# A change to a kernel

A Trainium2 kernel in Tile. Each change is traced through the code before it is run; then its result is given, and at the end why.

## The inputs

From the reference program:

~~~python
D_MODEL = 1024
BATCH = 1
SEQ = 1024
DEPTH = 1
DEC_BATCH = 1
DEC_SEQ = 64
PAST_LEN = 512
CHUNK = 64
RET_HEADS = 4
RET_DK = 128
RET_DV = 128
GLA_HEADS = 4
GLA_DK = 64
GLA_DV = 128
GLA_RANK = 16
GLA_TAU = 16.0
D_FF = 2816
CONV_W = 3
ROPE_BASE = 10000.0
EPS = 1e-6
RET_W = RET_HEADS * RET_DV
GLA_W = GLA_HEADS * GLA_DV
MIX_W = RET_W + GLA_W
IN_WIDTHS = (RET_HEADS * RET_DK, RET_HEADS * RET_DK, RET_W, RET_W,
             GLA_HEADS * GLA_DK, GLA_HEADS * GLA_DK, GLA_W, GLA_W, GLA_RANK)
D_IN = sum(IN_WIDTHS)
kernel_name = "hybrid_retention_gla_convffn_stream_step"
_drawn_inputs = setup_inputs
def setup_inputs(seed: int = 0) -> dict:
    key = jax.random.key(seed)
    ks = jax.random.split(key, 24)
    n = jax.random.normal
    f = jnp.float32
    return {
        "x_prompt": n(ks[0], (BATCH, SEQ, D_MODEL), f),
        "x_sample": n(ks[1], (DEC_BATCH, DEC_SEQ, D_MODEL), f),
        "c_prompt": n(ks[2], (BATCH, D_MODEL), f),
        "c_sample": n(ks[3], (DEC_BATCH, D_MODEL), f),
        "state_ret": 0.5 * n(ks[4], (DEPTH, DEC_BATCH, RET_HEADS, RET_DK, RET_DV), f),
        "state_gla": 0.5 * n(ks[5], (DEPTH, DEC_BATCH, GLA_HEADS, GLA_DK, GLA_DV), f),
        "cache_ffn_conv": n(ks[6], (DEPTH, DEC_BATCH, CONV_W - 1, D_FF), f),
        "w_ada": 0.3 * D_MODEL ** -0.5 * n(ks[7], (DEPTH, D_MODEL, 6 * D_MODEL), f),
        "b_ada": 0.02 * n(ks[8], (DEPTH, 6 * D_MODEL), f),
        "g_norm_mix": 1.0 + 0.05 * n(ks[9], (DEPTH, D_MODEL), f),
        "w_in": D_MODEL ** -0.5 * n(ks[10], (DEPTH, D_MODEL, D_IN), f),
        "w_a2": GLA_RANK ** -0.5 * n(ks[11], (DEPTH, GLA_RANK, GLA_HEADS * GLA_DK), f),
        "b_a2": 0.1 * n(ks[12], (DEPTH, GLA_HEADS * GLA_DK), f),
        "g_ret_norm": 1.0 + 0.05 * n(ks[13], (DEPTH, RET_W), f),
        "g_gla_norm": 1.0 + 0.05 * n(ks[14], (DEPTH, GLA_W), f),
        "w_out": MIX_W ** -0.5 * n(ks[15], (DEPTH, MIX_W, D_MODEL), f),
        "g_norm_ffn": 1.0 + 0.05 * n(ks[16], (DEPTH, D_MODEL), f),
        "w_ffn_in": D_MODEL ** -0.5 * n(ks[17], (DEPTH, D_MODEL, 2 * D_FF), f),
        "conv_w": 0.5 * n(ks[18], (DEPTH, CONV_W, D_FF), f),
        "conv_b": 0.02 * n(ks[19], (DEPTH, D_FF), f),
        "w_ffn_out": D_FF ** -0.5 * n(ks[20], (DEPTH, D_FF, D_MODEL), f),
        "g_final": 1.0 + 0.05 * n(ks[21], (D_MODEL,), f),
    }
def setup_inputs(seed=0):
    import zlib
    import numpy as np
    out = dict(_drawn_inputs(seed))
    spreads = {}
    factors = {'state_gla': 5.733,
     'cache_ffn_conv': 5.81,
     'g_ret_norm': 8.0,
     'g_gla_norm': 8.0,
     'conv_b': 34.574}
    for name, (base, spread) in spreads.items():
        noise = np.random.default_rng([zlib.crc32(name.encode()), seed]).standard_normal(out[name].shape)
        drawn = base * np.exp(spread * noise) if base else spread * noise
        out[name] = __import__('jax').numpy.asarray(drawn.astype(out[name].dtype))
    for name, factor in factors.items():
        out[name] = (out[name] * factor).astype(out[name].dtype)
    return out
~~~

## The kernel

This version passes the check below. Parts that the changes do not touch are left out, as marked.

~~~python
from contextlib import ExitStack
import numpy as np
import concourse.bass as bass
import concourse.tile as tile
from concourse import mybir
from concourse.masks import make_identity
from concourse._compat import with_exitstack
F32 = mybir.dt.float32
F32R = mybir.dt.float32r
I32 = mybir.dt.int32
AF = mybir.ActivationFunctionType
ALU = mybir.AluOpType
PSUM = bass.MemoryType.PSUM
P = 128
D = 1024
KD = D // P
SEQ = 1024
SMP = 64
CW = 384
NC3 = 3
WID = (384, 384, 320)
FF = 2816
NF = FF // P
EPS = 1e-6
RH = 4
DK = 128
GTAU = 16.0
PAST = 512
ROPE_BASE = 10000.0
LEVELS = (64, 32, 16, 8, 4, 2, 1)
FGROUPS = (2,) * 11
C_RQ, C_RK, C_RV, C_RG, C_GQ, C_GK, C_GV, C_GR, C_GA = (
    0, 512, 1024, 1536, 2048, 2304, 2560, 3072, 3584)
LOG_G = [float(np.log1p(-(2.0 ** (-5.0 - h)))) for h in range(RH)]
@with_exitstack
def stream_step_kernel(
    ctx, tc,
    x_prompt, x_sample, c_prompt, c_sample, state_ret, state_gla, cache_ffn_conv,
    w_ada, b_ada, g_norm_mix, w_in, w_a2, b_a2, g_ret_norm, g_gla_norm, w_out,
    g_norm_ffn, w_ffn_in, conv_w, conv_b, w_ffn_out, g_final,
    t_cos, t_sin, t_dec, t_xi, t_zeta, t_mask,
    y_prompt, y_sample, o_ret_p, o_gla_p, o_cache_p, o_ret_s, o_gla_s, o_cache_s,
):
    nc = tc.nc
    V, S, G, T = nc.vector, nc.scalar, nc.gpsimd, nc.tensor
    const = ctx.enter_context(tc.tile_pool(name="const", bufs=1))
    wp = ctx.enter_context(tc.tile_pool(name="wp", bufs=3))
    actp = ctx.enter_context(tc.tile_pool(name="actp", bufs=48))
    small = ctx.enter_context(tc.tile_pool(name="small", bufs=4))
    mxg = ctx.enter_context(tc.tile_pool(name="mxg", bufs=12))
    ps_mm = ctx.enter_context(tc.tile_pool(name="ps_mm", bufs=3, space=PSUM))
    ps_sc = ctx.enter_context(tc.tile_pool(name="ps_sc", bufs=2, space=PSUM))
    ps_o = ctx.enter_context(tc.tile_pool(name="ps_o", bufs=2, space=PSUM))
    ps_st = ctx.enter_context(tc.tile_pool(name="ps_st", bufs=1, space=PSUM))
    def bank(pool=ps_mm, tag="mm"):
        return pool.tile([P, 512], F32, tag=tag, name=tag)
    ident = const.tile([P, P], F32, name="ident")
    make_identity(nc, ident)
    ones = const.tile([P, 1], F32, name="ones")
    G.memset(ones, 1.0)
    zeros = const.tile([P, 64], F32, name="zeros")
    G.memset(zeros, 0.0)
    def rows(ap):
        return ap.rearrange("(k p) -> k p", p=P)
    def wload(src, nk, ncol):
        raw = wp.tile([P, nk, ncol], F32, tag="raw", name="raw", bufs=3)
        nc.sync.dma_start(out=raw, in_=src.rearrange("(k p) c -> p k c", p=P))
        return raw
    def wsplit(raw, nk, ncol):
        hi = wp.tile([P, nk, ncol], F32R, tag="hi", name="hi", bufs=3)
        lo = wp.tile([P, nk, ncol], F32R, tag="lo", name="lo", bufs=3)
        S.copy(out=hi, in_=raw)
        V.tensor_tensor(out=lo, in0=raw, in1=hi.bitcast(F32), op=ALU.subtract)
        return hi, lo
    def weights(src, nk, ncol):
        return wsplit(wload(src, nk, ncol), nk, ncol)
    def mm3(out, trip):
        n = len(trip)
        for i, (sh, sl, mh, ml) in enumerate(trip):
            T.matmul(out, sh, mh, start=(i == 0), stop=False)
            T.matmul(out, sh, ml, start=False, stop=False)
            T.matmul(out, sl, mh, start=False, stop=(i == n - 1))
    def act_pair():
        return (actp.tile([P, CW], F32R, tag="act", name="act_hi"),
                actp.tile([P, CW], F32R, tag="act", name="act_lo"))
    def rsqrt(v, n, tag):
        ii = small.tile([P, n], I32, tag=tag + "i", name=tag + "i", bufs=2)
        V.tensor_scalar(out=ii, in0=v.bitcast(I32), scalar1=1, scalar2=None,
                        op0=ALU.logical_shift_right)
        jj = small.tile([P, n], I32, tag=tag + "j", name=tag + "j", bufs=2)
        V.tensor_scalar(out=jj, in0=ii, scalar1=-1, scalar2=0x5F3759DF,
                        op0=ALU.mult, op1=ALU.add)
        r = jj.bitcast(F32)
        for it in range(3):
            a = small.tile([P, n], F32, tag=f"{tag}a", name=tag + "a", bufs=2)
            V.scalar_tensor_tensor(out=a, in0=v, scalar=-0.5, in1=r, op0=ALU.mult, op1=ALU.mult)
            V.tensor_tensor(out=a, in0=a, in1=r, op=ALU.mult)
            r2 = small.tile([P, n], F32, tag=f"{tag}r", name=tag + "r", bufs=3)
            V.scalar_tensor_tensor(out=r2, in0=a, scalar=1.5, in1=r, op0=ALU.add, op1=ALU.mult)
            r = r2
        return r
    NV1 = 92
    v1r = const.tile([NV1, P], F32, name="v1r")
    off = {}
    at = 0
    for name, src, n in (("cp", c_prompt[0], 8), ("cs", c_sample[0], 8), ("bada", b_ada[0], 48),
                         ("gmix", g_norm_mix[0], 8), ("gret", g_ret_norm[0], 4),
                         ("ggla", g_gla_norm[0], 4), ("gffn", g_norm_ffn[0], 8),
                         ("ba2", b_a2[0], 2)):
        nc.scalar.dma_start(out=v1r[at:at + n, :], in_=rows(src))
        off[name] = at
        at += n
    NV1 = at
    v1 = const.tile([P, NV1], F32, name="v1")
    pv = bank(ps_st, "st")
    T.transpose(out=pv[:, 0:NV1], in_=v1r[0:NV1, :], identity=ident[0:NV1, 0:NV1])
    V.tensor_copy(out=v1, in_=pv[:, 0:NV1])
    def vec(name, i=0, n=1):
        return v1[:, off[name] + i:off[name] + i + n]
    csil = const.tile([P, KD, 2], F32, name="csil")
    S.activation(out=csil.rearrange("p k j -> p j k"),
                 in_=v1[:, off["cp"]:off["cp"] + 16].rearrange("p (j k) -> p j k", j=2),
                 func=AF.Silu)
    A1 = const.tile([P, KD, 2], F32, name="A1")
    B1 = const.tile([P, KD, 2], F32, name="B1")
    A2 = const.tile([P, KD, 2], F32, name="A2")
    B2 = const.tile([P, KD, 2], F32, name="B2")
    G1 = const.tile([P, KD, 2], F32, name="G1")
    G2 = const.tile([P, KD, 2], F32, name="G2")
    bp1 = const.tile([P, 48], F32, name="bp1")
    V.tensor_scalar(out=bp1, in0=vec("bada", 0, 48), scalar1=1.0, scalar2=None, op0=ALU.add)
    def mod_write(dst, k, which, psum):
        col = which * 8 + k
        if which in (1, 4):
            g = vec("gmix" if which == 1 else "gffn", k)
            V.tensor_scalar(out=dst[:, k, :], in0=psum, scalar1=bp1[:, col:col + 1], scalar2=g,
                            op0=ALU.add, op1=ALU.mult)
        else:
            V.tensor_scalar(out=dst[:, k, :], in0=psum, scalar1=vec("bada", col), scalar2=None,
                            op0=ALU.add)
    def load_x(c, k2):
        xt = wp.tile([P, 3, 256], F32, tag="raw", name="xt", bufs=3)
        cs = slice(k2 * 256, (k2 + 1) * 256)
        nb = 3 if c < 2 else 2
        nc.sync.dma_start(out=xt[:, 0:nb, :], in_=x_prompt[0, c * CW:c * CW + nb * P, cs]
                          .rearrange("(j p) d -> p j d", p=P))
        if c == 2:
            G.memset(xt[SMP:P, 2, :], 0.0)
            nc.sync.dma_start(out=xt[0:SMP, 2, :], in_=x_sample[0, :, cs])
        return xt
    attn_ctx = ExitStack()
    headp = attn_ctx.enter_context(tc.tile_pool(name="headp", bufs=1, reuse_waits="tile"))
    attn = None
    xs = {}
    def load_chunk(c):
        for t in range(c * 3, c * 3 + 3):
            xt = headp.tile([P, D], F32, tag="xs", name="xs", bufs=9)
            if t < 8:
                nc.sync.dma_start(out=xt, in_=x_prompt[0, t * P:(t + 1) * P, :])
            else:
                G.memset(xt[SMP:P, :], 0.0)
                nc.sync.dma_start(out=xt[0:SMP, :], in_=x_sample[0])
            xs[t] = xt
    def norm_chunk(c):
        ssq = small.tile([P, 3], F32, tag="ssq", name="ssq", bufs=3)
        for j in range(3):
            junk = wp.tile([P, D], F32, tag="lo", name="junk", bufs=3)
            S.activation(out=junk, in_=xs[c * 3 + j], func=AF.Square, accum_out=ssq[:, j:j + 1])
        vv = small.tile([P, 3], F32, tag="vv", name="vv", bufs=3)
        V.tensor_scalar(out=vv, in0=ssq, scalar1=1.0 / D, scalar2=EPS, op0=ALU.mult, op1=ALU.add)
        rstd = rsqrt(vv, 3, "n")
        for j in range(3):
            V.tensor_scalar(out=xs[c * 3 + j], in0=xs[c * 3 + j], scalar1=rstd[:, j:j + 1],
                            scalar2=None, op0=ALU.mult)
    def ada_load(which, q):
        c0 = which * D + q * 256
        out = []
        for k4 in range(2):
            wa = headp.tile([P, 4, 256], F32, tag="wa", name="wa", bufs=6)
            nc.sync.dma_start(out=wa, in_=w_ada[0, k4 * 512:(k4 + 1) * 512, c0:c0 + 256]
                              .rearrange("(k p) c -> p k c", p=P))
            out.append(wa)
        return out
    def mod_pe(which, dst, q):
        wa = ada_load(which, q)
        pm = bank(ps_st, "st")
        for i in range(2):
            for kk in range(KD):
                T.matmul(pm[:, 2 * i:2 * i + 2], wa[kk // 4][:, kk % 4, i * P:(i + 1) * P],
                         csil[:, kk, :], start=(kk == 0), stop=(kk == KD - 1))
        for i in range(2):
            mod_write(dst, q * 2 + i, which, pm[:, 2 * i:2 * i + 2])
    def mod_dve(which, dst, q, quick):
        wa = ada_load(which, q)
        accs = [headp.tile([P, 256], F32, tag=f"acc{j}", name=f"acc{j}", bufs=2)
                for j in range(2)]
        for kk in range(KD):
            for j in range(2):
                w = wa[kk // 4][:, kk % 4, :]
                if kk == 0:
                    V.tensor_scalar(out=accs[j], in0=w, scalar1=csil[:, kk, j:j + 1],
                                    scalar2=None, op0=ALU.mult)
                else:
                    V.scalar_tensor_tensor(out=accs[j], in0=w, scalar=csil[:, kk, j:j + 1],
                                           in1=accs[j], op0=ALU.mult, op1=ALU.add)
        pm = bank(ps_st, "st")
        if quick:
            for i in range(2):
                for j in range(2):
                    T.matmul(pm[:, 2 * i + j:2 * i + j + 1], accs[j][:, i * P:(i + 1) * P], ones,
                             start=True, stop=True)
            src = pm
        else:
            for i in range(2):
                for j in range(2):
                    n = 2 * i + j
                    T.transpose(out=pm[:, n * P:(n + 1) * P], in_=accs[j][:, i * P:(i + 1) * P],
                                identity=ident)
            src = small.tile([P, 4], F32, tag="msum", name="msum", bufs=2)
            V.tensor_reduce(out=src, in_=pm.rearrange("p (n q) -> p n q", q=P),
                            axis=mybir.AxisListType.X, op=ALU.add)
        for i in range(2):
            mod_write(dst, q * 2 + i, which, src[:, 2 * i:2 * i + 2])
    h = [[None] * KD for _ in range(NC3)]
    def make_h(c, k):
        pt = bank(ps_sc, "sc")
        for j in range(3):
            T.transpose(out=pt[:, j * P:(j + 1) * P], in_=xs[c * 3 + j][:, k * P:(k + 1) * P],
                        identity=ident)
        hf = headp.tile([P, CW], F32, tag="hf", name="hf", bufs=3)
        for lo_, hi_, j in (((0, CW, 0),) if c < 2 else ((0, 256, 0), (256, CW, 1))):
            V.tensor_scalar(out=hf[:, lo_:hi_], in0=pt[:, lo_:hi_], scalar1=A1[:, k, j:j + 1],
                            scalar2=B1[:, k, j:j + 1], op0=ALU.mult, op1=ALU.add)
        hh, hl = act_pair()
        S.copy(out=hh, in_=hf)
        G.tensor_tensor(out=hl, in0=hf, in1=hh.bitcast(F32), op=ALU.subtract)
        h[c][k] = (hh, hl)
    load_chunk(0)
    norm_chunk(0)
    for q in range(4):
        mod_dve(1, A1, q, True)
        mod_pe(0, B1, q)
        if q in (1, 2):
            load_chunk(q)
            norm_chunk(q)
        for k in (2 * q, 2 * q + 1):
            make_h(0, k)
    for c in (1, 2):
        for k in range(KD):
            make_h(c, k)
    def win(c0, ncol=P, k0=0, nk=KD):
        return weights(w_in[0, k0 * P:(k0 + nk) * P, c0:c0 + ncol], nk, ncol)
    def proj(c0, evac, src=None, acts=None):
        hi, lo = win(c0) if src is None else src
        for c in range(NC3):
            ps = bank()
            w = WID[c]
            a = (acts or h)[c]
            mm3(ps[:, 0:w], [(hi[:, k, :], lo[:, k, :], a[k][0][:, 0:w], a[k][1][:, 0:w])
                             for k in range(KD)])
            evac(c, w, ps)
    mix = [[None] * KD for _ in range(NC3)]
    def gate_evac(m):
        def f(c, w, ps):
            mt = mxg.tile([P, CW], F32, tag="mx", name="mix", bufs=12)
            S.activation(out=mt[:, 0:w], in_=ps[:, 0:w], func=AF.Silu)
            mix[c][m] = mt
        return f
    def late_gate(m):
        def f(c, w, ps):
            gt = attn.tile([P, CW], F32, tag="t1", name="gate", bufs=3)
            S.activation(out=gt[:, 0:w], in_=ps[:, 0:w], func=AF.Silu)
            mt = mix[c][m]
            V.tensor_tensor(out=mt[:, 0:w], in0=mt[:, 0:w], in1=gt[:, 0:w], op=ALU.mult)
        return f
    for m in range(4):
        proj(C_GR + m * P, gate_evac(4 + m))
    for which, dst in ((2, G1), (4, A2), (3, B2), (5, G2)):
        for q in range(4):
            mod_dve(which, dst, q, False)
    attn_ctx.close()
    attn_ctx = ExitStack()
    attn = attn_ctx.enter_context(tc.tile_pool(name="attn", bufs=3, reuse_waits="tile"))
    gla_ctx = ExitStack()
    glap = gla_ctx.enter_context(tc.tile_pool(name="glap", bufs=3, reuse_waits="tile"))
    tmask = glap.tile([P, 128 + 64 * len(LEVELS)], I32, name="tmask", bufs=1)
    wa2 = glap.tile([32, 256], F32, name="wa2", bufs=1)
    nc.scalar.dma_start(out=tmask, in_=t_mask)
    for r in range(2):
        nc.scalar.dma_start(out=wa2[16 * r:16 * r + 16, :], in_=w_a2[0])
    qbd = []
    for i in range(3):
        z = glap.tile([P, 3, 2, 64], F32, name=f"qbd{i}", bufs=1)
        G.memset(z, 0.0)
        qbd.append(z)
    sbd = []
    for i in range(3):
        z = glap.tile([P, 2, P], F32, name=f"sbd{i}", bufs=1)
        G.memset(z, 0.0)
        sbd.append(z)
    rga = wp.tile([P, KD, 16], F32, tag="rga", name="rga", bufs=1)
    nc.sync.dma_start(out=rga, in_=w_in[0, :, C_GA:C_GA + 16].rearrange("(k p) c -> p k c", p=P))
    wga = wp.tile([P, KD, 32], F32R, tag="wga", name="wga", bufs=1)
    wgb = wp.tile([P, KD, 32], F32R, tag="wgb", name="wgb", bufs=1)
    S.copy(out=wga[:, :, 0:16], in_=rga)
    V.tensor_tensor(out=wga[:, :, 16:32], in0=rga, in1=wga[:, :, 0:16].bitcast(F32),
                    op=ALU.subtract)
    S.copy(out=wgb[:, :, 0:16], in_=rga)
    S.copy(out=wgb[:, :, 16:32], in_=zeros[:, 0:1, None].broadcast_to([P, KD, 16]))
    ga = []
    for c in range(NC3):
        w = WID[c]
        ps = bank()
        for k in range(KD):
            T.matmul(ps[0:32, 0:w], wga[:, k, :], h[c][k][0][:, 0:w], start=(k == 0), stop=False)
            T.matmul(ps[0:32, 0:w], wgb[:, k, :], h[c][k][1][:, 0:w], start=False,
                     stop=(k == KD - 1))
        gt = glap.tile([32, CW], F32, tag="ga", name="ga", bufs=3)
        S.copy(out=gt[:, 0:w], in_=ps[0:32, 0:w])
        ga.append(gt)
    def vproj(c0):
        u = [win(c0, 256, 0, 4), win(c0, 256, 4, 4)]
        vt = []
        for c in range(NC3):
            v = attn.tile([P, 3, 256], F32, tag="v", name="v", bufs=3)
            for j in range(3):
                ps = bank()
                trip = []
                for k in range(KD):
                    hi, lo = u[k // 4]
                    a = h[c][k]
                    sl = slice(j * P, (j + 1) * P)
                    trip.append((a[0][:, sl], a[1][:, sl], hi[:, k % 4, :], lo[:, k % 4, :]))
                mm3(ps[:, 0:256], trip)
                S.copy(out=v[:, j, :], in_=ps[:, 0:256])
            vt.append(v)
        return vt
    def ragged(tag, pool=None):
        t = (pool or attn).tile([P, CW], F32, tag=tag, name=tag, bufs=3)
        return t
    def gla_pair(p):
        bt = []
        for c in range(NC3):
            w = WID[c]
            px = bank(ps_sc, "sc")
            T.matmul(px[:, 0:w], wa2[:, p * P:(p + 1) * P], ga[c][:, 0:w], start=True, stop=True)
            e = attn.tile([P, CW], F32, tag="t1", name="e", bufs=3)
            mn = attn.tile([P, CW], F32, tag="t2", name="mn", bufs=3)
            S.activation(out=e[:, 0:w], in_=px[:, 0:w], func=AF.Abs, bias=vec("ba2", p))
            V.tensor_scalar(out=mn[:, 0:w], in0=px[:, 0:w], scalar1=vec("ba2", p), scalar2=0.0,
                            op0=ALU.add, op1=ALU.min)
            S.activation(out=e[:, 0:w], in_=e[:, 0:w], func=AF.Exp, scale=-1.0)
            S.activation(out=e[:, 0:w], in_=e[:, 0:w], func=AF.Ln, bias=1.0)
            if w < CW:
                G.memset(mn[:, w:CW], 0.0)
            G.tensor_tensor(out=mn[:, 0:w], in0=mn[:, 0:w], in1=e[:, 0:w], op=ALU.subtract)
            b = glap.tile([P, CW], F32, tag="b", name="b", bufs=3)
            for j in range(3):
                sl = slice(j * P, (j + 1) * P)
                V.tensor_tensor_scan(out=b[:, sl], data0=ones.broadcast_to([P, P]),
                                     data1=mn[:, sl], initial=0.0, op0=ALU.mult, op1=ALU.add)
            bt.append(b)
        qt, kt = [], []
        def ev(lst, tag, scale):
            def f(c, w, ps):
                t = attn.tile([P, CW], F32, tag=tag, name=tag, bufs=3)
                if w < CW:
                    G.memset(t[:, w:CW], 0.0)
                if scale is None:
                    V.tensor_copy(out=t[:, 0:w], in_=ps[:, 0:w])
                else:
                    V.tensor_scalar(out=t[:, 0:w], in0=ps[:, 0:w], scalar1=scale, scalar2=None,
                                    op0=ALU.mult)
                lst.append(t)
            return f
        proj(C_GQ + p * P, ev(qt, "q", 0.125))
        proj(C_GK + p * P, ev(kt, "k", None))
        vt = vproj(C_GV + p * 256)
        sst = None
        for c in range(NC3):
            q, k, b, v = qt[c], kt[c], bt[c], vt[c]
            b3 = b.rearrange("p (j t) -> p j t", t=P)
            att = glap.tile([P, 3, 2, P], F32, tag="att", name="att", bufs=1)
            G.memset(att, 0.0)
            for hd in range(2):
                r = slice(hd * 64, hd * 64 + 64)
                pd = bank(ps_sc, "sc")
                for j in range(3):
                    T.matmul(pd[:, j * P:(j + 1) * P], k[r, j * P:(j + 1) * P],
                             q[r, j * P:(j + 1) * P], start=True, stop=True)
                V.copy_predicated(
                    out=att[:, :, hd, :],
                    mask=tmask[:, 0:P][:, None, :].broadcast_to([P, 3, P]),
                    data=pd[:, 0:CW].rearrange("p (j t) -> p j t", t=P))
            for li, cc in enumerate(LEVELS):
                nb = CW // (2 * cc)
                bv = b.rearrange("p (n t) -> p n t", t=2 * cc)
                dd = attn.tile([P, CW], F32, tag="t1", name="dd", bufs=3)
                dv = dd.rearrange("p (n t) -> p n t", t=2 * cc)
                G.tensor_tensor(out=dv, in0=bv,
                                in1=bv[:, :, cc - 1:cc].broadcast_to([P, nb, 2 * cc]),
                                op=ALU.subtract)
                S.activation(out=dv[:, :, 0:cc], in_=dv[:, :, 0:cc], func=AF.Exp,
                             scale=-1.0 / GTAU)
                S.activation(out=dv[:, :, cc:2 * cc], in_=dv[:, :, cc:2 * cc], func=AF.Exp,
                             scale=1.0 / GTAU)
                kk = attn.tile([P, CW], F32, tag="t2", name="kk", bufs=3)
                V.tensor_tensor(out=kk, in0=k, in1=dd, op=ALU.mult)
                z = qbd[li % 3]
                qv = q.rearrange("p (j n two t) -> p j n two t", j=3, two=2, t=cc)
                d5 = dd.rearrange("p (j n two t) -> p j n two t", j=3, two=2, t=cc)
                for hd in range(2):
                    r = slice(hd * 64, hd * 64 + 64)
                    zo = z[r, :, hd, :].rearrange("p j (n t) -> p j n t", t=cc)
                    V.tensor_tensor(out=zo, in0=qv[r, :, :, 1, :], in1=d5[r, :, :, 1, :],
                                    op=ALU.mult)
                pl = bank(ps_sc, "sc")
                for j in range(3):
                    T.matmul(pl[:, j * P:(j + 1) * P], kk[:, j * P:(j + 1) * P],
                             z[:, j, :, :], start=True, stop=True)
                ao = att.rearrange("p j h (n two t) -> p (j h) n two t", two=2, t=cc)
                mo = 128 + 64 * li
# ... lines 423 to 427 left out
            qe = attn.tile([P, CW], F32, tag="qe", name="qe", bufs=2)
            S.activation(out=qe, in_=b, func=AF.Exp, scale=1.0 / GTAU)
            G.tensor_tensor(out=qe, in0=qe, in1=q, op=ALU.mult)
            eL = small.tile([P, 3], F32, tag="eL", name="eL", bufs=2)
            S.activation(out=eL, in_=b3[:, :, P - 1], func=AF.Exp, scale=1.0 / GTAU)
            kh = attn.tile([P, CW], F32, tag="t1", name="kh", bufs=3)
            kh3 = kh.rearrange("p (j t) -> p j t", t=P)
            G.tensor_tensor(out=kh3, in0=b3, in1=b3[:, :, P - 1:P].broadcast_to([P, 3, P]),
                            op=ALU.subtract)
            S.activation(out=kh, in_=kh, func=AF.Exp, scale=-1.0 / GTAU)
            V.tensor_tensor(out=kh, in0=kh, in1=k, op=ALU.mult)
            pk = bank(ps_sc, "sc")
            for j in range(3):
                T.transpose(out=pk[:, j * P:(j + 1) * P], in_=kh[:, j * P:(j + 1) * P],
                            identity=ident)
            khT = attn.tile([P, CW], F32, tag="kT", name="khT", bufs=2)
            V.tensor_copy(out=khT, in_=pk[:, 0:CW])
            on = attn.tile([P, 3, 2, P], F32, tag="on", name="on", bufs=1)
            st = small.tile([P, 6, 6], F32, tag="bst", name="bst", bufs=2)
            mv = small.tile([P, 6, 2], F32, tag="bmv", name="bmv", bufs=2)
            for j in range(3):
                gi = c * 3 + j
                if gi == 8:
                    sst = sbd[2]
                    for hd in range(2):
                        nc.sync.dma_start(out=sst[hd * 64:hd * 64 + 64, hd, :],
                                          in_=state_gla[0, 0, 2 * p + hd])
                po = bank(ps_o, "o")
                if sst is not None:
                    T.matmul(po[:, 0:256], qe[:, j * P:(j + 1) * P], sst, start=True, stop=False)
                for hd in range(2):
                    T.matmul(po[:, hd * P:(hd + 1) * P], att[:, j, hd, :],
                             v[:, j, hd * P:(hd + 1) * P], start=(sst is None),
                             stop=(sst is None or hd == 1))
                S.copy(out=on[:, j, :, :], in_=po[:, 0:256])
                for hd in range(2):
                    V.bn_stats(out=st[:, 2 * j + hd, :], in_=on[:, j, hd, :])
                    V.bn_aggr(out=mv[:, 2 * j + hd, :], in_=st[:, 2 * j + hd, :])
                pst = bank(ps_st, "st")
                T.matmul(pst[:, 0:256], khT[:, j * P:(j + 1) * P], v[:, j, :], start=True,
                         stop=True)
                ns = sbd[gi % 2]
                for hd in range(2):
                    r = slice(hd * 64, hd * 64 + 64)
                    if sst is None:
                        V.tensor_copy(out=ns[r, hd, :], in_=pst[r, hd * P:(hd + 1) * P])
                    else:
                        V.scalar_tensor_tensor(out=ns[r, hd, :], in0=sst[r, hd, :], scalar=eL[r, j:j + 1],
                                               in1=pst[r, hd * P:(hd + 1) * P], op0=ALU.mult,
                                               op1=ALU.add)
                sst = ns
                if gi >= 7:
                    dst = o_gla_p if gi == 7 else o_gla_s
                    for hd in range(2):
                        nc.sync.dma_start(out=dst[0, 0, 2 * p + hd],
                                          in_=ns[hd * 64:hd * 64 + 64, hd, :])
            ms = small.tile([P, 6], F32, tag="ms", name="ms", bufs=2)
            V.tensor_tensor(out=ms, in0=mv[:, :, 0], in1=mv[:, :, 0], op=ALU.mult)
            V.scalar_tensor_tensor(out=ms, in0=ms, scalar=EPS, in1=mv[:, :, 1], op0=ALU.add,
                                   op1=ALU.add)
            rs = rsqrt(ms, 6, "g")
            for j in range(3):
# ... lines 490 to 494 left out
            for hd in range(2):
                pt = bank(ps_sc, "sc")
                for j in range(3):
                    T.transpose(out=pt[:, j * P:(j + 1) * P], in_=on[:, j, hd, :], identity=ident)
                mt = mix[c][4 + 2 * p + hd]
                V.scalar_tensor_tensor(out=mt[:, 0:w], in0=pt[:, 0:w],
                                       scalar=vec("ggla", 2 * p + hd), in1=mt[:, 0:w],
                                       op0=ALU.mult, op1=ALU.mult)
    def ret_head(hd, vt, vo):
        qt, kt = [], []
        def ev(lst, tag):
            def f(c, w, ps):
                s0 = c * CW
                t1 = attn.tile([P, CW], F32, tag="t1", name="t1", bufs=3)
                t2 = attn.tile([P, CW], F32, tag="t2", name="t2", bufs=3)
                V.tensor_tensor(out=t1[:, 0:w], in0=ps[:, 0:w], in1=tcos[:, s0:s0 + w],
                                op=ALU.mult)
                V.tensor_tensor(out=t2[0:64, 0:w], in0=ps[64:128, 0:w],
                                in1=tsin[64:128, s0:s0 + w], op=ALU.mult)
                V.tensor_tensor(out=t2[64:128, 0:w], in0=ps[0:64, 0:w],
                                in1=tsin[0:64, s0:s0 + w], op=ALU.mult)
                t = attn.tile([P, CW], F32, tag=tag, name=tag, bufs=3)
                if w < CW:
                    G.memset(t[:, w:CW], 0.0)
                G.tensor_tensor(out=t[:, 0:w], in0=t1[:, 0:w], in1=t2[:, 0:w], op=ALU.add)
                lst.append(t)
            return f
        proj(C_RQ + hd * P, ev(qt, "q"))
        proj(C_RK + hd * P, ev(kt, "k"))
        g = LOG_G[hd]
        sst = None
        for c in range(NC3):
            q, k, v = qt[c], kt[c], vt[c]
            psc = bank(ps_sc, "sc")
            for j in range(3):
                sl = slice(j * P, (j + 1) * P)
                T.matmul(psc[:, sl], k[:, sl], q[:, sl], start=True, stop=True)
            att = attn.tile([P, 3, P], F32, tag="qs", name="ratt", bufs=2)
            V.tensor_tensor(out=att, in0=psc[:, 0:CW].rearrange("p (j t) -> p j t", t=P),
                            in1=tdec[:, hd, None, :].broadcast_to([P, 3, P]), op=ALU.mult)
            qx = attn.tile([P, 3, P], F32, tag="qe", name="qx", bufs=2)
            G.tensor_tensor(out=qx, in0=q.rearrange("p (j t) -> p j t", t=P),
                            in1=txi[:, hd, None, :].broadcast_to([P, 3, P]), op=ALU.mult)
            pk = bank(ps_sc, "sc")
            for j in range(3):
                sl = slice(j * P, (j + 1) * P)
                T.transpose(out=pk[:, sl], in_=k[:, sl], identity=ident)
            kz = attn.tile([P, CW], F32, tag="kT", name="kz", bufs=2)
            if c < 2:
                S.activation(out=kz, in_=pk[:, 0:CW], func=AF.Copy, scale=tzeta[:, hd:hd + 1])
            else:
                S.activation(out=kz[:, 0:256], in_=pk[:, 0:256], func=AF.Copy,
                             scale=tzeta[:, hd:hd + 1])
                S.activation(out=kz[:, 256:CW], in_=pk[:, 256:CW], func=AF.Copy,
                             scale=tzeta[:, RH + hd:RH + hd + 1])
            on = attn.tile([P, 3, P], F32, tag="on", name="ron", bufs=1)
            st = small.tile([P, 3, 6], F32, tag="bst", name="bst", bufs=2)
            mv = small.tile([P, 3, 2], F32, tag="bmv", name="bmv", bufs=2)
            po = bank(ps_o, "o")
            for j in range(3):
                gi = c * 3 + j
                sl = slice(j * P, (j + 1) * P)
                if gi == 8:
                    sst = small.tile([P, P], F32, tag="state", name="rstate", bufs=4)
                    nc.sync.dma_start(out=sst, in_=state_ret[0, 0, hd])
                T.matmul(po[:, sl], att[:, j, :], v[:, j, vo:vo + P], start=True,
                         stop=(sst is None))
                if sst is not None:
                    T.matmul(po[:, sl], qx[:, j, :], sst, start=False, stop=True)
                S.copy(out=on[:, j, :], in_=po[:, sl])
                V.bn_stats(out=st[:, j, :], in_=on[:, j, :])
                V.bn_aggr(out=mv[:, j, :], in_=st[:, j, :])
                pst = bank(ps_st, "st")
                T.matmul(pst[:, 0:P], kz[:, sl], v[:, j, vo:vo + P], start=True, stop=True)
                ns = small.tile([P, P], F32, tag="state", name="rstate", bufs=4)
                if sst is None:
                    V.tensor_copy(out=ns, in_=pst[:, 0:P])
                else:
                    gl = float(np.exp(g * (P if gi < 8 else SMP)))
                    V.scalar_tensor_tensor(out=ns, in0=sst, scalar=gl, in1=pst[:, 0:P],
                                           op0=ALU.mult, op1=ALU.add)
                sst = ns
                if gi >= 7:
                    nc.sync.dma_start(out=(o_ret_p if gi == 7 else o_ret_s)[0, 0, hd], in_=ns)
            ve = small.tile([P, 3], F32, tag="ve", name="ve", bufs=2)
            V.tensor_scalar(out=ve, in0=mv[:, :, 1], scalar1=EPS, scalar2=None, op0=ALU.add)
            rs = rsqrt(ve, 3, "r")
            for j in range(3):
                V.tensor_scalar(out=on[:, j, :], in0=on[:, j, :],
                                scalar1=mv[:, j, 0:1], scalar2=rs[:, j:j + 1], op0=ALU.subtract,
                                op1=ALU.mult)
            pt = bank(ps_sc, "sc")
            for j in range(3):
                T.transpose(out=pt[:, j * P:(j + 1) * P], in_=on[:, j, :], identity=ident)
            w = WID[c]
            mt = retp.tile([P, CW], F32, tag="mx", name="mix", bufs=12)
# ... lines 591 to 595 left out
    retp = attn_ctx.enter_context(tc.tile_pool(name="retp", bufs=1, reuse_waits="tile"))
    tcos = retp.tile([P, SEQ + SMP], F32, name="tcos")
    tsin = retp.tile([P, SEQ + SMP], F32, name="tsin")
    tdec = retp.tile([P, RH, P], F32, name="tdec")
    txi = retp.tile([P, RH, P], F32, name="txi")
    tzeta = retp.tile([P, 2 * RH], F32, name="tzeta")
# ... lines 602 to 622 left out
    ffn = ctx.enter_context(tc.tile_pool(name="ffn", bufs=2, reuse_waits="tile"))
    cwr = ffn.tile([88, P], F32, name="cwr", bufs=1)
    nc.scalar.dma_start(out=cwr[0:66, :], in_=conv_w[0].rearrange("j (f p) -> (j f) p", p=P))
    nc.scalar.dma_start(out=cwr[66:88, :], in_=rows(conv_b[0]))
    chr_ = ffn.tile([44, P], F32, name="chr", bufs=1)
    nc.scalar.dma_start(out=chr_, in_=cache_ffn_conv[0, 0].rearrange("j (f p) -> (j f) p", p=P))
    cw = ffn.tile([P, 88], F32, name="cw", bufs=1)
    ch = ffn.tile([P, 44], F32, name="ch", bufs=1)
    pv = bank(ps_st, "st")
    T.transpose(out=pv[:, 0:88], in_=cwr, identity=ident[0:88, 0:88])
    T.transpose(out=pv[:, 88:132], in_=chr_, identity=ident[0:44, 0:44])
    V.tensor_copy(out=cw, in_=pv[:, 0:88])
    V.tensor_copy(out=ch, in_=pv[:, 88:132])
    tails = ffn.tile([P, 2, 2, NF], F32, name="tails", bufs=1)
# ... lines 637 to 639 left out
    def parts(c):
        return ((0, WID[c], 0),) if c < 2 else ((0, 256, 0), (256, 320, 1))
    for c in range(NC3):
        w = WID[c]
        for k in range(KD):
# ... lines 645 to 650 left out
            xt = (mxg if k < 4 else ffn).tile([P, CW], F32, tag="mx", name="x2", bufs=12)
            S.copy(out=xt[:, 0:w], in_=pt[:, 0:w])
            x2[c][k] = xt
        sqs = ffn.tile([P, CW], F32, tag="sqs", name="sqs", bufs=2)
        for m in range(KD):
# ... lines 656 to 665 left out
            else:
                sq = ffn.tile([P, CW], F32, tag="yf", name="sq", bufs=2)
# ... lines 668 to 670 left out
        vv = small.tile([P, 3], F32, tag="vv", name="vv", bufs=3)
# ... lines 672 to 675 left out
        V.tensor_scalar(out=vv, in0=pn[:, 0:3], scalar1=1.0 / D, scalar2=EPS, op0=ALU.mult,
                        op1=ALU.add)
# ... lines 678 to 682 left out
        for k in range(KD):
            tt = ffn.tile([P, CW], F32, tag="cv", name="tt", bufs=2)
# ... lines 685 to 694 left out
    AB = SEQ + SMP + 4
    SS = SEQ + 2
    def cwv(j, f):
        return cw[:, j * NF + f:j * NF + f + 1]
    def ffn_tile(f):
        ab = ffn.tile([P, AB], F32, tag="ab", name="ab", bufs=2)
# ... lines 701 to 703 left out
        def eva(c, w, ps):
            if c < 2:
                S.copy(out=ab[:, 2 + c * CW:2 + c * CW + w], in_=ps[:, 0:w])
            else:
                S.copy(out=ab[:, 2 + 768:2 + SEQ], in_=ps[:, 0:256])
                S.copy(out=ab[:, SS + 2:SS + 2 + SMP], in_=ps[:, 256:320])
        proj(f * P, eva, src=weights(w_ffn_in[0, :, f * P:(f + 1) * P], KD, P), acts=h2)
        cv = ffn.tile([P, AB], F32, tag="cv", name="cv", bufs=2)
        n = AB - 2
        V.tensor_scalar(out=cv[:, 0:n], in0=ab[:, 0:n], scalar1=cwv(0, f),
                        scalar2=cw[:, 66 + f:67 + f], op0=ALU.mult, op1=ALU.add)
        V.scalar_tensor_tensor(out=cv[:, 0:n], in0=ab[:, 1:n + 1], scalar=cwv(1, f),
                               in1=cv[:, 0:n], op0=ALU.mult, op1=ALU.add)
        V.scalar_tensor_tensor(out=cv[:, 0:n], in0=ab[:, 2:n + 2], scalar=cwv(2, f),
                               in1=cv[:, 0:n], op0=ALU.mult, op1=ALU.add)
        G.tensor_copy(out=tails[:, 0, :, f], in_=ab[:, SEQ:SEQ + 2])
        G.tensor_copy(out=tails[:, 1, :, f], in_=ab[:, AB - 2:AB])
        S.activation(out=cv[:, 0:n], in_=cv[:, 0:n], func=AF.Silu)
        ys = []
        def evu(c, w, ps):
            yf = ffn.tile([P, CW], F32, tag="yf", name="yf", bufs=2)
# ... lines 725 to 731 left out
            yh = ffn.tile([P, CW], F32R, tag="y", name="yh", bufs=18)
            yl = ffn.tile([P, CW], F32R, tag="y", name="yl", bufs=18)
# ... lines 734 to 767 left out
    for s, dst in ((0, o_cache_p), (1, o_cache_s)):
        pc = bank(ps_st, "st")
        T.transpose(out=pc[0:2 * NF, 0:P], in_=tails[:, s, :, :].rearrange("p j f -> p (j f)"),
                    identity=ident)
        cs = small.tile([2 * NF, P], F32, tag="cs", name="cs", bufs=2)
        V.tensor_copy(out=cs, in_=pc[0:2 * NF, 0:P])
        nc.sync.dma_start(out=dst[0, 0].rearrange("j (f p) -> (j f) p", p=P), in_=cs)
    gfin = wp.tile([P, D], F32, tag="hi", name="gfin", bufs=3)
    nc.scalar.dma_start(out=gfin, in_=g_final[None, :].broadcast_to([P, D]))
    for t in range(9):
        c, j = divmod(t, 3)
        n = P if t < 8 else SMP
        ss = small.tile([P, 2], F32, tag="fss", name="fss", bufs=2)
        halves = []
        for hf in range(2):
# ... lines 783 to 786 left out
            junk = wp.tile([P, 512], F32, tag="lo", name="junk", bufs=3)
            S.activation(out=junk[0:n], in_=pt[0:n], func=AF.Square, accum_out=ss[0:n, hf:hf + 1])
            halves.append(pt)
        vv = small.tile([P, 1], F32, tag="fvv", name="fvv", bufs=2)
        V.tensor_tensor(out=vv[0:n], in0=ss[0:n, 0:1], in1=ss[0:n, 1:2], op=ALU.add)
        if n < P:
            G.memset(vv[n:P], 1.0)
        V.tensor_scalar(out=vv, in0=vv, scalar1=1.0 / D, scalar2=EPS, op0=ALU.mult, op1=ALU.add)
        rstd = rsqrt(vv, 1, "f")
        yt = wp.tile([P, D], F32, tag="raw", name="yt", bufs=3)
# ... lines 797 to 831 left out
_INS = ["x_prompt", "x_sample", "c_prompt", "c_sample", "state_ret", "state_gla",
        "cache_ffn_conv", "w_ada", "b_ada", "g_norm_mix", "w_in", "w_a2", "b_a2", "g_ret_norm",
        "g_gla_norm", "w_out", "g_norm_ffn", "w_ffn_in", "conv_w", "conv_b", "w_ffn_out", "g_final"]
_TAB = ["t_cos", "t_sin", "t_dec", "t_xi", "t_zeta", "t_mask"]
_OUTS = [(1, 1024, 1024), (1, 64, 1024), (1, 1, 4, 128, 128), (1, 1, 4, 64, 128), (1, 1, 2, 2816),
         (1, 1, 4, 128, 128), (1, 1, 4, 64, 128), (1, 1, 2, 2816)]
def kernel(**inputs):
# ... lines 839 to 843 left out
    for name in _INS + _TAB:
        a = np.ascontiguousarray(inputs[name] if name in _INS else tabs[name])
        arrays[f"in_{name}_dram"] = a
        args.append(nc.dram_tensor(f"in_{name}_dram", a.shape, mybir.dt.from_np(a.dtype),
                                   kind="ExternalInput").ap())
    for i, shape in enumerate(_OUTS):
        args.append(nc.dram_tensor(f"out_{i}_dram", shape, F32, kind="ExternalOutput").ap())
# ... lines 851 to 855 left out
~~~

## The check

Each version is built for the chip and then run in the instruction-level simulator with its race detector on. The run must end, and the outputs must be finite and agree with the reference within bounds. A version can fail by a data race, a semaphore race, a deadlock, NaN or inf, wrong values, a read of memory that it has not written, or a refusal by the build. The simulator fills memory that was never written with NaN and refuses most reads of bytes that still belong to an earlier tile. Tile gives a tile its slot at its first write; tiles of one tag take their slots in the order in which the code first writes them, while other ready work may be reordered; a deadlock over slots is found when the kernel is built.

## Change 1, to the kernel above

~~~diff
--- before.py
+++ after.py
@@ -121,6 +121,15 @@
     S.activation(out=csil.rearrange("p k j -> p j k"),
                  in_=v1[:, off["cp"]:off["cp"] + 16].rearrange("p (j k) -> p j k", j=2),
                  func=AF.Silu)
+    csa = const.tile([P, KD, 4], F32R, name="csa")
+    csb = const.tile([P, KD, 4], F32R, name="csb")
+    V.tensor_copy(out=csa[:, :, 0:2], in_=csil)
+    V.tensor_tensor(out=csa[:, :, 2:4], in0=csil, in1=csa[:, :, 0:2].bitcast(F32),
+                    op=ALU.subtract)
+    V.tensor_copy(out=csb[:, :, 0:2], in_=csil)
+    V.tensor_copy(out=csb[:, :, 2:4], in_=zeros[:, 0:16].rearrange("p (k j) -> p k j", j=2))
+    sel = const.tile([4, 2], F32, name="sel")
+    V.tensor_tensor(out=sel, in0=ident[0:4, 0:2], in1=ident[0:4, 2:4], op=ALU.add)
     A1 = const.tile([P, KD, 2], F32, name="A1")
     B1 = const.tile([P, KD, 2], F32, name="B1")
     A2 = const.tile([P, KD, 2], F32, name="A2")
@@ -164,7 +173,7 @@
     def norm_chunk(c):
         ssq = small.tile([P, 3], F32, tag="ssq", name="ssq", bufs=3)
         for j in range(3):
-            junk = wp.tile([P, D], F32, tag="lo", name="junk", bufs=3)
+            junk = headp.tile([P, D], F32, tag="wal", name="junk", bufs=2)
             S.activation(out=junk, in_=xs[c * 3 + j], func=AF.Square, accum_out=ssq[:, j:j + 1])
         vv = small.tile([P, 3], F32, tag="vv", name="vv", bufs=3)
         V.tensor_scalar(out=vv, in0=ssq, scalar1=1.0 / D, scalar2=EPS, op0=ALU.mult, op1=ALU.add)
@@ -172,55 +181,58 @@
         for j in range(3):
             V.tensor_scalar(out=xs[c * 3 + j], in0=xs[c * 3 + j], scalar1=rstd[:, j:j + 1],
                             scalar2=None, op0=ALU.mult)
-    def ada_load(which, q):
+    def mod_quick(which, dst, q):
         c0 = which * D + q * 256
-        out = []
+        pr = bank(ps_st, "st")
         for k4 in range(2):
-            wa = headp.tile([P, 4, 256], F32, tag="wa", name="wa", bufs=6)
+            wa = headp.tile([P, 4, 256], F32, tag="wa", name="wa", bufs=3)
             nc.sync.dma_start(out=wa, in_=w_ada[0, k4 * 512:(k4 + 1) * 512, c0:c0 + 256]
                               .rearrange("(k p) c -> p k c", p=P))
-            out.append(wa)
-        return out
-    def mod_pe(which, dst, q):
-        wa = ada_load(which, q)
+            wh = headp.tile([P, 4, 256], F32R, tag="wah", name="wah", bufs=2)
+            wl = headp.tile([P, 4, 256], F32R, tag="wal", name="wal", bufs=2)
+            S.copy(out=wh, in_=wa)
+            V.tensor_tensor(out=wl, in0=wa, in1=wh.bitcast(F32), op=ALU.subtract)
+            for k in range(4):
+                kk = k4 * 4 + k
+                T.matmul(pr[0:4, 0:256], csa[:, kk, :], wh[:, k, :], start=(kk == 0), stop=False)
+                T.matmul(pr[0:4, 0:256], csb[:, kk, :], wl[:, k, :], start=False,
+                         stop=(kk == KD - 1))
+        rw = headp.tile([4, 256], F32, tag="rw", name="rw", bufs=2)
+        S.copy(out=rw, in_=pr[0:4, 0:256])
         pm = bank(ps_st, "st")
         for i in range(2):
-            for kk in range(KD):
-                T.matmul(pm[:, 2 * i:2 * i + 2], wa[kk // 4][:, kk % 4, i * P:(i + 1) * P],
-                         csil[:, kk, :], start=(kk == 0), stop=(kk == KD - 1))
+            T.matmul(pm[:, 2 * i:2 * i + 2], rw[:, i * P:(i + 1) * P], sel, start=True, stop=True)
         for i in range(2):
             mod_write(dst, q * 2 + i, which, pm[:, 2 * i:2 * i + 2])
-    def mod_dve(which, dst, q, quick):
-        wa = ada_load(which, q)
-        accs = [headp.tile([P, 256], F32, tag=f"acc{j}", name=f"acc{j}", bufs=2)
+    def mod_piece(which, dst, q, pool):
+        accs = [pool.tile([P, 512], F32, tag=f"acc{j}", name=f"acc{j}", bufs=1)
                 for j in range(2)]
-        for kk in range(KD):
-            for j in range(2):
-                w = wa[kk // 4][:, kk % 4, :]
-                if kk == 0:
-                    V.tensor_scalar(out=accs[j], in0=w, scalar1=csil[:, kk, j:j + 1],
-                                    scalar2=None, op0=ALU.mult)
-                else:
-                    V.scalar_tensor_tensor(out=accs[j], in0=w, scalar=csil[:, kk, j:j + 1],
-                                           in1=accs[j], op0=ALU.mult, op1=ALU.add)
-        pm = bank(ps_st, "st")
-        if quick:
-            for i in range(2):
+        for k2 in range(4):
+            c0 = which * D + q * 512
+            raw = wload(w_ada[0, k2 * 256:(k2 + 1) * 256, c0:c0 + 512], 2, 512)
+            for k in range(2):
+                kk = k2 * 2 + k
                 for j in range(2):
-                    T.matmul(pm[:, 2 * i + j:2 * i + j + 1], accs[j][:, i * P:(i + 1) * P], ones,
-                             start=True, stop=True)
-            src = pm
-        else:
-            for i in range(2):
-                for j in range(2):
-                    n = 2 * i + j
-                    T.transpose(out=pm[:, n * P:(n + 1) * P], in_=accs[j][:, i * P:(i + 1) * P],
-                                identity=ident)
-            src = small.tile([P, 4], F32, tag="msum", name="msum", bufs=2)
-            V.tensor_reduce(out=src, in_=pm.rearrange("p (n q) -> p n q", q=P),
+                    if kk == 0:
+                        V.tensor_scalar(out=accs[j], in0=raw[:, k, :],
+                                        scalar1=csil[:, kk, j:j + 1], scalar2=None,
+                                        op0=ALU.mult)
+                    else:
+                        V.scalar_tensor_tensor(out=accs[j], in0=raw[:, k, :],
+                                               scalar=csil[:, kk, j:j + 1], in1=accs[j],
+                                               op0=ALU.mult, op1=ALU.add)
+        sums = small.tile([P, 4, 2], F32, tag="msum", name="msum", bufs=2)
+        for j in range(2):
+            pm = bank(ps_st, "st")
+            for i in range(4):
+                T.transpose(out=pm[:, i * P:(i + 1) * P], in_=accs[j][:, i * P:(i + 1) * P],
+                            identity=ident)
+            V.tensor_reduce(out=sums[:, :, j], in_=pm.rearrange("p (n q) -> p n q", q=P),
                             axis=mybir.AxisListType.X, op=ALU.add)
-        for i in range(2):
-            mod_write(dst, q * 2 + i, which, src[:, 2 * i:2 * i + 2])
+        for i in range(4):
+            mod_write(dst, q * 4 + i, which, sums[:, i, :])
+    pieces = [(which, dst, q) for which, dst in ((2, G1), (4, A2), (3, B2), (5, G2))
+              for q in range(2)]
     h = [[None] * KD for _ in range(NC3)]
     def make_h(c, k):
         pt = bank(ps_sc, "sc")
@@ -237,9 +249,12 @@
         h[c][k] = (hh, hl)
     load_chunk(0)
     norm_chunk(0)
+    first = {}
     for q in range(4):
-        mod_dve(1, A1, q, True)
-        mod_pe(0, B1, q)
+        mod_quick(1, A1, q)
+        mod_quick(0, B1, q)
+        if q < 3:
+            first[q] = weights(w_in[0, :, C_GR + q * P:C_GR + (q + 1) * P], KD, P)
         if q in (1, 2):
             load_chunk(q)
             norm_chunk(q)
@@ -274,10 +289,7 @@
             V.tensor_tensor(out=mt[:, 0:w], in0=mt[:, 0:w], in1=gt[:, 0:w], op=ALU.mult)
         return f
     for m in range(4):
-        proj(C_GR + m * P, gate_evac(4 + m))
-    for which, dst in ((2, G1), (4, A2), (3, B2), (5, G2)):
-        for q in range(4):
-            mod_dve(which, dst, q, False)
+        proj(C_GR + m * P, gate_evac(4 + m), src=first.get(m))
     attn_ctx.close()
     attn_ctx = ExitStack()
     attn = attn_ctx.enter_context(tc.tile_pool(name="attn", bufs=3, reuse_waits="tile"))
@@ -298,10 +310,10 @@
         z = glap.tile([P, 2, P], F32, name=f"sbd{i}", bufs=1)
         G.memset(z, 0.0)
         sbd.append(z)
-    rga = wp.tile([P, KD, 16], F32, tag="rga", name="rga", bufs=1)
+    rga = glap.tile([P, KD, 16], F32, tag="rga", name="rga", bufs=1)
     nc.sync.dma_start(out=rga, in_=w_in[0, :, C_GA:C_GA + 16].rearrange("(k p) c -> p k c", p=P))
-    wga = wp.tile([P, KD, 32], F32R, tag="wga", name="wga", bufs=1)
-    wgb = wp.tile([P, KD, 32], F32R, tag="wgb", name="wgb", bufs=1)
+    wga = glap.tile([P, KD, 32], F32R, tag="wga", name="wga", bufs=1)
+    wgb = glap.tile([P, KD, 32], F32R, tag="wgb", name="wgb", bufs=1)
     S.copy(out=wga[:, :, 0:16], in_=rga)
     V.tensor_tensor(out=wga[:, :, 16:32], in0=rga, in1=wga[:, :, 0:16].bitcast(F32),
                     op=ALU.subtract)
@@ -374,8 +386,10 @@
                 lst.append(t)
             return f
         proj(C_GQ + p * P, ev(qt, "q", 0.125))
+        mod_piece(*pieces.pop(0), attn)
         proj(C_GK + p * P, ev(kt, "k", None))
         vt = vproj(C_GV + p * 256)
+        mod_piece(*pieces.pop(0), attn)
         sst = None
         for c in range(NC3):
             q, k, b, v = qt[c], kt[c], bt[c], vt[c]
@@ -520,6 +534,7 @@
                 lst.append(t)
             return f
         proj(C_RQ + hd * P, ev(qt, "q"))
+        mod_piece(*pieces.pop(0), attn)
         proj(C_RK + hd * P, ev(kt, "k"))
         g = LOG_G[hd]
         sst = None
~~~

### Trace

1. Hunks in order.
   - `csa`, `csb` ([128,8,4] F32R) and `sel` ([4,2]) join `const`.
   - `junk` moves from `wp` tag "lo" to `headp` tag "wal".
   - `ada_load`, `mod_pe` and `mod_dve` go. `mod_quick` (tags wa, wah, wal, rw, two "st" banks) and `mod_piece` (acc0/acc1, "raw", "msum", two "st" banks) come, with the `pieces` list.
   - The first loop calls `mod_quick` and prefetches three gate weights into `first`, which the gate projections take.
   - `rga`, `wga`, `wgb` move to `glap`.
   - Two pieces run in `gla_pair`, one in `ret_head`.

2. New constants. Are all bytes written before use? `csa[:, :, 0:2]` and `csa[:, :, 2:4]` cover all four columns, as do the two `csb` copies. `zeros[:, 0:16]` lies inside 64 columns and was memset. `sel` adds `ident[0:4, 0:2]` to `ident[0:4, 2:4]`: rows are [1,0], [0,1], [1,0], [0,1]. Both VectorE inputs start at partition 0, so the quadrant hazard of the Trainium skill's VectorE page does not arise. Every byte has a writer.

3. Arithmetic of `mod_quick`. With c = ch + cl and w = wh + wl, `csa` gives rows 0-1 ch·wh and rows 2-3 cl·wh; `csb` adds ch·wl to rows 0-1 and zero to rows 2-3. `sel` sums row 0 with 2 and row 1 with 3: c·wh + ch·wl. Only cl·wl is dropped, as `mm3` does. Indices: k4=0, k=0 gives kk=0, rows 0-127; kk=4 reads `wh[:, 0, :]` of the second load, rows 512-639; kk=7 is the last, with stop on the `csb` matmul. Result `pm[:, 2i:2i+2]` is [128,2] for column block q*2+i, which is what `mod_write` takes. The values agree.

4. PSUM in `mod_quick`. Does a start flag destroy a partial sum? `start=(kk == 0)` occurs only on the `csa` matmul; fifteen later matmuls add to the same 4×256 outputs, and "st" holds a bank alone. The PSUM page says start clears bits over bank × quadrant, not data, so the i=1 start in `pm` leaves the finished i=0 columns intact. `pr` has its last read in `S.copy(out=rw, ...)`, before `pm` is first written into the single "st" slot; `pm` depends on `rw`, so release precedes need. The copy reads only the 4×256 written region. TensorE operands are SBUF, F32R with F32R, then `rw` with `sel`, both F32 on partitions 0-3. No conflict remains here.

5. Slots of the first phase. wal has 2 slots: three junks of `norm_chunk(0)`, then wl per k4. A junk ends at its activation, a wl at its fourth `csb` matmul, all earlier in code than the third successor's need. wa (3) ends at the subtract; wah (2) at the matmuls. Junk and wl are both 4096 bytes. Could `first` deadlock the "hi"/"lo" slots? q=0,1,2 fill all three of each and keep them. Between there and the gates stand `load_chunk`, `norm_chunk`, `mod_quick`, `make_h`; with junk gone from "lo", none takes "hi" or "lo". Gate m=0 consumes first[0]; `first.get(3)` is None, so m=3 goes through `win` and takes the slot freed by m=0. Code order itself is a valid execution.

6. Is the prefetched data the right weight? `first[q]` reads columns C_GR + q*128 with KD=8 blocks, the same slice as `win(C_GR + m*P)`, and the tuple is (hi, lo) as `proj` unpacks. The match is exact.

7. `mod_piece`. q in {0,1}, c0 = which*1024 + q*512. Trip k2=0: rows 0-255, kk 0 and 1, first write by `tensor_scalar` at kk=0. Trip k2=2: kk 4, 5. Last k2=3: kk 6, 7. Four transposes fill all 512 columns of `pm`, the reduce over 128 gives [128,4] into `sums[:, :, j]`; both j are written before `mod_write(..., sums[:, i, :])` with k = q*4+i, 0..7. `pm` is allocated inside the j loop, so the single bank is released by the reduce before the second one is written. acc0/acc1 with one buffer wait for the previous piece's transposes, which are earlier in code. The "raw" slots are freed by VectorE reads in order and no "hi"/"lo" is needed. That closes both values and slots.

8. Do the pops cover the list? 4 destinations × 2 = 8 pieces. `gla_pair` pops two for p in 0,1 = 4; `ret_head` pops one for four heads = 4. The calling lines are among those left out, but the outputs need 2 pairs and 4 heads. `G1`, `A2`, `B2`, `G2` have their uses in the omitted output and FFN parts; all pieces precede `ffn` if the heads do. `attn` is the new pool at each call, passed as an argument. `pieces` captures dst objects that exist by then.

9. Space, first phase. headp: before xs 36864 + wa 24576 + acc 4096 + hf 4608 = 70144; after xs 36864 + wa 12288 + wah 8192 + wal 8192 + rw 2048 + hf 4608 = 72192. Growth 2048, `const` at most 288, msum no more than 64; `wp` loses 512+1024+1024 = 2560. Net not above before.

10. Space, retention phase, 32-byte rounding. wp 36864, actp 73728, mxg 18432, const 2624, small 5248: 136896. attn: t1 4608, t2 4608, v 9216, q 4608, k 4608, qe 3072, kT 3072, on 3072, qs 3072, acc 4096 = 44032. retp: 4352+4352+2048+2048+32+18432 = 31264. Sum 212192 against about 212,800 (about 208 KiB: 224 KiB less 16 KiB, the SBUF page): about 600 bytes spare, assuming glap is closed, which the omitted lines must do, since before the change both together would exceed the limit too. The GLA phase has 44032 + glap 25856 = 69888, below 75296. It fits, narrowly.

11. Moved `wga`, `wgb`: columns 0-15 and 16-31 are written as before, read in the `ga` loop while `glap` is open. Reuse of headp bytes is covered by `reuse_waits="tile"` and dependencies. The junk's removal from "lo" takes no wait that others needed.

12. Weighing: no fault met. The riskiest new access is the held `first` weights in three slots, closed by `first.get(m)` and the moved `junk`; next is the margin of about 600 bytes and the 4-column F32R stationary operand, on which the Trainium skill states no refusal. The forecast is that the version passes.

Verdict before the run: it passes the check (chance of passing: 82 in 100).

### Result

The version passed the check.

## Why change 1 passed

A near version deadlocked:

~~~text
DeadlockException: Deadlock detected!
Tile junk_481 (needed by I-482, InstActivation from kernel.py::177) is waiting for a slot of tag 'lo' of pool 'wp' (bufs=3); all of that tag's slots are held by lo_237, lo_335, lo_470.
Tile hi_1036 (needed by I-1038, InstTensorCopy from kernel.py::72) is waiting for a slot of tag 'hi' (without tag= or offset=, a tile's tag is its name) of pool 'wp' (bufs=3); all of that tag's slots are held by hi_236, hi_334, hi_469.
Tile raw_1346 (needed by I-1347, InstDMACopy from kernel.py::67) is waiting for a slot of tag 'raw' (without tag= or offset=, a tile's tag is its name) of pool 'wp' (bufs=3); all of that tag's slots are held by raw_1034, raw_1250, raw_1340.
[cut]
~~~

From that version to this one:

~~~diff
--- before.py
+++ after.py
@@ -174,5 +174,5 @@
         ssq = small.tile([P, 3], F32, tag="ssq", name="ssq", bufs=3)
         for j in range(3):
-            junk = wp.tile([P, D], F32, tag="lo", name="junk", bufs=3)
+            junk = headp.tile([P, D], F32, tag="wal", name="junk", bufs=2)
             S.activation(out=junk, in_=xs[c * 3 + j], func=AF.Square, accum_out=ssq[:, j:j + 1])
         vv = small.tile([P, 3], F32, tag="vv", name="vv", bufs=3)
~~~

The easiest break is the prefetch `first[q] = weights(...)`. At q = 0, 1, 2 it takes all three `hi` and all three `lo` slots. Each set stays held until its gate `proj`, whose last matmuls read `h[2]`.

In trip q = 2 the code then calls `load_chunk(q)` and `norm_chunk(q)`. The chunk's `xs` must be normalised before `make_h(2, k)` can build `h[2]`. A `junk` in tag "lo" there would need a slot that only gates m = 0, 1 and 2 free, and each of them needs `h[2]`: a cycle. `junk = headp.tile([P, D], F32, tag="wal", name="junk", bufs=2)` opens it. Slots of "wal" are freed by the square activation or by `mod_quick`'s matmuls, and neither waits on a gate.

The near version differs only in that line. Its message shows junk_481, needed by the activation I-482, waiting for 'lo' of 'wp', all held by lo_237, lo_335, lo_470: three sets, as the prefetch leaves them. By position junk_481 is likely the first junk of chunk 2, and hi_1036 likely the `hi` tile of gate m = 3's weights, stuck behind hi_236, hi_334, hi_469.

The deciding rule, that a tile waits until a slot of its tag is released, comes from the code's `bufs=3` and the message.

On a chip. No chip run of this version is shown, and a pass in the simulator leaves that open.

The trace in hindsight. The forecast was right. Step 5 decided it: three prefetches hold "hi" and "lo", and with `junk` moved nothing before the gates takes either.

Step 5 has one false count: "all earlier in code than the third successor's need". Tag "wal" has `bufs=2`, so a slot is wanted again by the second successor; the release is still earlier in code, so the conclusion stands.

The sums of steps 9 and 10 recount as stated: 70144, 72192, 212192, 25856. Steps 8 and 10 rested on left-out lines, namely the calls of `gla_pair` and `ret_head` and the closing of `glap`. The pass settles for the checker the space margin and the four-column F32R operand.

To carry over. When tiles are prefetched into every slot of a tag and held for later consumers, check each tile of that tag first written in between: if every one of those consumers needs a result of the instruction that writes it, the build deadlocks; giving that tile another tag, as here, is one cure.
